# A change to a kernel

A Trainium2 kernel in raw Bass. Each change is traced through the code before it is run; then its result is given, and at the end why.

## The inputs

From the reference program:

~~~python
D_MODEL = 2048
BATCH = 1
SEQ = 256
DEPTH = 1
D_MIX = D_MODEL
D_POOL = D_MIX // 2
POOL_WINDOWS = (2, 4, 8, 16)
N_POOL_GROUPS = len(POOL_WINDOWS)
POOL_GROUP_DIM = D_POOL // N_POOL_GROUPS
D_GLA = D_MIX - D_POOL
GLA_HEADS = 4
GLA_DV = D_GLA // GLA_HEADS
GLA_DK_TOTAL = D_GLA // 2
GLA_DK = GLA_DK_TOTAL // GLA_HEADS
GLA_GATE_RANK = 16
GATE_LOGIT_NORMALIZER = 16.0
CHUNK = 64
D_IN = D_POOL + 2 * GLA_DK_TOTAL + 2 * D_GLA + GLA_GATE_RANK
D_FF = 5632
EPS = 1e-6
DEPTH_2 = 2
HEAD_DIM = 128
N_HEADS_A = D_MODEL // HEAD_DIM
N_KV_A = 4
ROT_DIM = HEAD_DIM // 4
IDX_HEADS = 16
IDX_DIM = 64
IDX_ROT = IDX_DIM // 4
TOPK_MAX = 256
N_HEADS_B = D_MODEL // HEAD_DIM
N_KV_B = 4
BLOCK_Q = 128
PLE_DIM = 256
ROPE_THETA = 500000.0
LN_EPS = 1e-5
N_A_LAYERS = DEPTH_2 // 2
N_B_LAYERS = DEPTH_2 - N_A_LAYERS
ALPHA = (2.0 * DEPTH_2) ** 0.25
BETA = (8.0 * DEPTH_2) ** -0.25
WIDTH_A = N_HEADS_A * HEAD_DIM
KVW_A = N_KV_A * HEAD_DIM
WIDTH_B = N_HEADS_B * HEAD_DIM
def setup_inputs(seed=0):
    out = dict(first_inputs(seed))
    for name, value in second_inputs(seed + 1).items():
        if name != "x":
            out[name + "_2"] = value
    return out
def setup_inputs(seed=0):
    import zlib
    import numpy as np
    out = dict(_drawn_inputs(seed))
    spreads = {}
    factors = {'ffn1_norm': 6.188,
     'mix_norm': 3.862,
     'b_alpha': 8.0,
     'gla_norm': 8.0,
     'ffn2_norm': 8.0,
     'final_norm': 3.204}
    for name, (base, spread) in spreads.items():
        noise = np.random.default_rng([zlib.crc32(name.encode()), seed]).standard_normal(out[name].shape)
        drawn = base * np.exp(spread * noise) if base else spread * noise
        out[name] = __import__('jax').numpy.asarray(drawn.astype(out[name].dtype))
    for name, factor in factors.items():
        out[name] = (out[name] * factor).astype(out[name].dtype)
    return out
~~~

## The kernel

This version passes the check below. Parts that the changes do not touch are left out, as marked.

~~~python
from contextlib import ExitStack
import numpy as np
import concourse.bass as bass
from concourse import mybir
F32 = mybir.dt.float32
F32R = mybir.dt.float32r
I32 = mybir.dt.int32
ALU = mybir.AluOpType
ACT = mybir.ActivationFunctionType
AX = mybir.AxisListType
P = 128
SEQ = 256
TT = SEQ // P
# ... lines 14 to 16 left out
NB = 512
HB = NB // 2
QB = 32
CH = 8
SPLIT = 4
# ... lines 22 to 27 left out
KVH, HD = 4, 128
# ... lines 29 to 61 left out
class Stage:
    def __init__(self, name, kind, n, tiles, pair, weights, width=NB):
        self.name, self.kind, self.n, self.tiles = name, kind, n, tiles
        self.pair, self.weights, self.width = pair, weights, width
        self.r0 = self.a0 = 0
        self.before = {}
# ... lines 68 to 71 left out
        self.turn0 = None
        self.after = None
    def chunk_tiles(self, c):
        if self.kind == "ple":
            return [c % 2]
        if self.tiles == KT:
            return [2 * c, 2 * c + 1]
        return [2 * c, 2 * c + 1] if c < 4 else [4 + c]
class Batch:
    def __init__(self, source, pair, kt, gain=None):
        self.source, self.pair, self.kt, self.gain = source, pair, kt, gain
        self.number = None
# ... lines 84 to 91 left out
def build(nc, A, out, upto=None):
    ctx = ExitStack()
    with ctx:
# ... lines 95 to 109 left out
        def sem(name):
            if name not in sems:
                sems[name] = ctx.enter_context(nc.semaphore(name))
            return sems[name]
# ... lines 114 to 125 left out
        at = overlaid([("tm", [P, TT, D], F32)], [("hid", [P, 2, TT, HB], F32), ("hidq", [P, 2, 4, 2, TT, QB], F32),
                                               ("hidf", [P, 2, 4, 2, TT, QB], F32)])
        tm, hid, hidq, hidf = at["tm"], at["hid"], at["hidq"], at["hidf"]
# ... lines 129 to 134 stand in the diff
        sg = sb("sg", [P, 2, TT, HB])
        sgw = sg[:, :, :, :].rearrange("p a t n -> p a (t n)")
        ae = overlaid([("band", [P, 4, TT, SEQ], F32), ("wpool", [P, 4, 2, SEQ], F32), ("ex", [P, TT, NB], F32)],
# ... lines 138 to 158 left out
        ident = const("ident")
# ... lines 160 to 169 left out
        turned_t, moved_t = (x[:, :, :, :, :, :].rearrange("p u f j t n -> p (u f j t n)").rearrange("p (f j t n) -> p f j t n", f=4, j=4, t=TT)
                             for x in (hidq, hidf))
        bank = [ctx.enter_context(nc.psum_tensor(f"bank{b}", [P, NB], F32)) for b in range(8)]
# ... lines 173 to 181 left out
        W = A
        stages = ffn("ffn1", W["ffn1_w_in"], W["ffn1_w_out"], "P", "Q")
# ... lines 184 to 205 left out
        if upto is not None:
            stages = stages[:[s.name for s in stages].index(upto) + 1]
        by_name = {s.name: s for s in stages}
# ... lines 209 to 214 left out
        def columns(buf, kt0=0):
            return lambda kt: [buf[:, t, (kt - kt0 + j) * P:(kt - kt0 + j + 1) * P] for j in range(2) for t in range(TT)]
        follows = {"ffn1_out2": ("P", "mix"), "mix_out": ("Q", "ffn2"), "ffn2_out2": ("Q", "final"), "gate0": ("P", None)}
        turned_blocks = 0
        for n, s in enumerate(stages):
            nxt = stages[n + 1] if n + 1 < len(stages) else None
            if s.name == "mix_out":
# ... lines 222 to 245 stand in the diff
        for s in stages:
            for b in s.ahead:
# ... lines 248 to 255 stand in the diff
                        for b in s.mid.get(c, []):
                            b.number, latest[b.pair, b.kt], n = n, n, n + 1
                    if c == 4:
                        for b in s.before.get(k, []):
                            b.number, latest[b.pair, b.kt], n = n, n, n + 1
                    if k == 0 and s.kind not in ("ffn_out", "ple") and s is not stages[0]:
                        s.need[c] = latest.get((s.pair, s.chunk_tiles(c)[-1] // 2 * 2), -1) + 1
        def batches_of(s, k, peeled):
            return list(s.before.get(k, [])) if peeled else []
# ... lines 265 to 271 stand in the diff
            if not peeled:
                return None
            if s.turn0 is not None and k >= behind:
                return s, k - behind
            if s.after is not None and k < behind - 1:
# ... lines 277 to 296 left out
        if "a_kv" in by_name:
# ... lines 298 to 304 left out
            for g in range(KVH):
                for name, m in (("qa0", 0), ("qa1", 1), ("l0", 2), ("l10", 3), ("l11", 0), ("pt0", 1), ("pt10", 2), ("pt11", 3),
                                ("oa0", 0), ("oa1", 1)):
                    plan(f"{name}_{g}", m)
        if "b_kv" in by_name:
# ... lines 310 to 317 stand in the diff
        freed_s = [sem(f"bank_freed_{b}") for b in range(8)]
        emitted = {b: 0 for b in range(8)}
        issued = [0]
        def use(name):
            b, n = uses[name]
            assert emitted[b] == n, name
            emitted[b] += 1
            if n:
                nc.tensor.wait_ge(freed_s[b], n)
            if b in (4, 5) and issued[0]:
                nc.tensor.wait_ge(t_done, issued[0])
            return bank[b]
        def filled(ins, name):
            ins.then_inc(full[uses[name][0]], 1)
# ... lines 332 to 337 left out
        def wait_freed(eng, name):
            b, n = uses[name]
            eng.wait_ge(freed_s[b], n + 1)
        landed = [sem(f"weights_landed_{c}") for c in range(CH)]
        hi_done, lo_done, chunk_used = sem("weights_hi_done"), sem("weights_lo_done"), sem("chunk_used")
        acc_free = sem("acc_free")
        t_full, t_hi, t_done = sem("transposed"), sem("operand_hi_done"), sem("operand_done")
        silu_done = sem("silu_done")
        hid_turned, hid_hi, hid_done = sem("hidden_turned"), sem("hidden_hi_done"), sem("hidden_done")
# ... lines 347 to 349 left out
        blk_turned, blk_stored, blk_moved, blk_hi, blk_done = sem("block_turned"), sem("block_stored"), sem("block_moved"), sem("block_hi_done"), sem("block_done")
        ident_in, const_in = sem("ident_in"), sem("const_in")
        LO0, USED0, FREE0, HID0 = CH, SPLIT, 2, 2
        def round_before(s, k):
            if k:
                return s.name, k - 1
            q = stages[stages.index(s) - 1]
            return q.name, q.n - 1
# ... lines 358 to 362 left out
        def angles(dve, link):
# ... lines 364 to 370 left out
            ang, turns, left = (trig[:, i, :, :] for i in range(3))
# ... lines 372 to 393 left out
        def gla_pe(pe, stage, k, c):
# ... lines 395 to 411 left out
            def chunk_states(n):
                t, half = n // 2, n % 2
# ... lines 414 to 526 left out
                act.copy(pair_hi["P"][:, kt:kt + 2, :], aq["pool_out"][:, kt:kt + 2, :]).then_inc(sem("pool_split_hi"), 1)
# ... lines 528 to 550 left out
        def gla_dve(dve, link, stage, k, c):
# ... lines 552 to 581 left out
            elif stage == "mix_gate" and k == 0 and c in (1, 2, 4):
                n = (1, 2, 4).index(c)
                for j in range(2):
# ... lines 585 to 587 left out
                    else:
                        wait_freed(dve, f"kv{n - 1}{j}")
                        t, half = n // 2, n % 2
# ... lines 591 to 599 left out
                dve.tensor_tensor(pair_lo["P"][:, kt:kt + 2, :], aq["pool_out"][:, kt:kt + 2, :],
                                  pair_hi["P"][:, kt:kt + 2, :].bitcast(F32), ALU.subtract).then_inc(sem("pool_split"), 1)
# ... lines 602 to 615 left out
        def attention_a_pe(pe, stage, k, c):
            proj, kt_, ikt = ap["a_proj"], ae["kt_a"], ae["ikt"]
# ... lines 618 to 695 left out
        def attention_a_act(act, stage, k, c):
            proj = ap["a_proj"]
# ... lines 698 to 747 left out
        def mixer_a_pool(pool):
            tail, proj = ae["index_tail"], ap["a_proj"]
# ... lines 750 to 765 left out
        def attention_a_dve(dve, link, stage, k, c):
            tail, isc, work, am, proj = ae["index_tail"], ae["isc"], ae["iwork"], ae["amask"], ap["a_proj"]
# ... lines 768 to 781 left out
            for n in index_step(stage, k, c):
                t, pair0, half = index_use(n)
# ... lines 784 to 796 left out
            turns = {("a_kv", 1, 2): (0, range(0, 4)), ("a_kv", 1, 4): (0, range(4, 8)), ("a_kv", 1, 6): (1, range(0, 3)),
# ... lines 798 to 853 left out
        def summed_parts(i):
            places = [aq["unit_qr"][:, n, :] for n in range(4)] + [ae["unit_er"][:, n, :] for n in range(5)]
            whole = 1 if i == 1 else 0
            return places[3 * i + 1 - whole], places[3 * i + whole], unit(i)[whole]
# ... lines 858 to 861 left out
        def attention_b_pe(pe, stage, k, c):
            proj = aq["b_proj"]
            g, before = group_of("b_q", "b_gate", stage, k), last_group(stage, k)
            if (stage, k, c) == ("b_q", 0, 1):
                pe.wait_ge(acc_free, by_name["b_kv"].a0 + 2 + FREE0)
                for t in range(TT):
                    b = use(f"kb{t}")
# ... lines 869 to 875 stand in the diff
                ntri, nones = (ab["signs_b"][:, n * P:(n + 1) * P] for n in range(2))
                for i in range(3):
                    b = use(f"fb{i}_{before}")
                    terms = [(ntri, part) for part in summed_parts(i)[:2]]
                    if i == 1:
                        terms += [(nones, part) for part in summed_parts(2)[:2]]
# ... lines 882 to 902 stand in the diff
                    b = use(f"ob{t}_{before}")
                    for i in range(4):
                        for st in range(t + 1):
# ... lines 906 to 911 stand in the diff
            if (stage, k, c) == ("b_q", 0, 1):
                for t in range(TT):
# ... lines 914 to 934 stand in the diff
                    for func, src, scale, bias in ((ACT.Abs, b[:, :], 1.0, 0.0), (ACT.Exp, a_, -1.0, 0.0), (ACT.Ln, a_, 1.0, 1.0)):
                        act.activation(a_, src, func, scale=scale, bias=bias).then_inc(sem("stick_log"), 1)
# ... lines 937 to 949 stand in the diff
                for n, i in enumerate((1, 0, 2)):
# ... lines 951 to 968 stand in the diff
            strict = const("strict").unsqueeze(1).to_broadcast([P, 4, P])
            def masked(dst, src, what):
                pool.tensor_tensor(dst.rearrange("p (a b) -> p a b", a=4), src.rearrange("p (a b) -> p a b", a=4),
                                   strict, ALU.mult).then_inc(sem(what), 1)
            for g in range(KVH):
# ... lines 974 to 989 left out
        def beside_dve(dve, link, stage, k, c):
            gla_dve(dve, link, stage, k, c)
            attention_a_dve(dve, link, stage, k, c)
            attention_b_dve(dve, link, stage, k, c)
        block = ctx.enter_context(nc.Block())
        @block.sync
        def _(sp):
            xv = A["x"].rearrange("a (t p) n -> p (a t) n", p=P)
# ... lines 998 to 1008 left out
            def store_block(s, k):
                sp.wait_ge(blk_turned, s.turn0 + k + 1)
                if s.turn0 + k:
                    sp.wait_ge(blk_done, s.turn0 + k)
                for q in range(4):
                    sp.dma_start(block_store[:, :, q, :].rearrange("f n r -> n f r"),
                                 s.turned[0][q * QB:(q + 1) * QB, :, :, :, :].rearrange("n f j t r -> n f (j t r)")).then_inc(blk_stored, 16)
            def move_block(s, k):
                sp.wait_ge(blk_stored, 64 * (s.turn0 + k + 1))
                sp.dma_start(s.turned[1][:, :, :, :, :].rearrange("p q j t r -> p q (j t r)"),
                             block_store[:, :, :, :].rearrange("f n q r -> (f n) q r")).then_inc(blk_moved, 16)
            for s in stages:
                w, k0, n0 = s.weights
                def load(k, u):
                    for c in range(CH):
                        tiles = s.chunk_tiles(c)
                        lo, n = k0 + tiles[0] * P, len(tiles) * P
                        if s is stages[0] and isinstance(k, int) and k == 0:
                            sp.dma_start(xfeat[:, 2 * c:2 * c + 2, :], xt[:, 2 * c:2 * c + 2, :]).then_inc(sem(f"x_in_{c}"), 16)
                        sp.wait_ge(lo_done, (s.r0 + k) * CH + (c + 1))
                        col = n0 + (c // 2) * NB if s.kind == "ple" else n0 + k * NB
                        for i in range(2):
                            if s.kind == "ffn_in":
                                src = w[lo:lo + n, i, bass.ds(n0 + k * HB, HB)].rearrange("(j p) f -> p j f", p=P)
                                dst = raw[:, c, 0:2, i * HB:(i + 1) * HB]
                            elif len(tiles) == 2:
                                src = w[lo + i * P:lo + (i + 1) * P, bass.ds(col, s.width)]
                                dst = raw[:, c, i, 0:s.width]
                            else:
# ... lines 1038 to 1046 stand in the diff
                        elif made:
                            move_hidden(*made)
                        block = turned_behind(s, k, isinstance(k, int), 2) if c in (3, 4) else None
# ... lines 1050 to 1055 left out
            for k in range(3):
                sp.wait_ge(acc_free, FREE0 + last.a0 + k + 1)
                sp.dma_start(view[:, :, k * NB:(k + 1) * NB], h[:, :, k * NB:(k + 1) * NB]).then_inc(sem("stored"), 16)
            for n, (t, w_) in enumerate(LAST_PIECES):
                sp.wait_ge(sem("last_out"), n + 1)
                cols_ = slice(3 * NB + w_.start, 3 * NB + w_.stop)
                sp.dma_start(view[:, t, cols_], h[:, t, cols_]).then_inc(sem("stored"), 16)
            sp.wait_ge(sem("stored"), 96)
        @block.gpsimd
        def _(pool):
            pool.memset(ident, 1.0).then_inc(sem("ident_ones"), 1)
            pool.wait_ge(sem("ident_ones"), 1)
            pool.affine_select(out=ident, in_=ident, pattern=[[-1, P]], compare_op=ALU.is_equal, fill=0.0, base=0,
                               channel_multiplier=1).then_inc(ident_in, 1)
            pool.wait_ge(chunk_used, CH + USED0)
            pool.dma_start(con[:, P:], A["consts"][:, P:]).then_inc(const_in, 16)
# ... lines 1072 to 1077 stand in the diff
            pool.dma_start(ae["band"][:, :, :, :], A["band"]).then_inc(sem("pool_in"), 16)
            pool.dma_start(ae["wpool"][:, :, :, :], A["w_pool"].rearrange("g (c p) d -> p g c d", p=P)).then_inc(sem("pool_in"), 16)
            if "a_index" in by_name:
                pool.wait_ge(chunk_used, by_name["mix_out"].r0 * CH + 1 + USED0)
                pool.dma_start(bc[:, 0, :], A["final_norm"].partition_broadcast(P)).then_inc(sem("final_in"), 16)
            if "a_kv" in by_name:
                mixer_a_pool(pool)
            for i, nm in enumerate(("a_out", "b_out")):
                if nm not in by_name:
# ... lines 1087 to 1092 stand in the diff
                    mixer_b_pool(pool)
        @block.tensor
        def _(pe):
            pe.sem_inc(chunk_used, USED0)
            def transposes(s, b, u):
                number, parity, pair, kt, gain = b.number, b.number % 2, b.pair, b.kt, b.gain
                dst = bank[4 + parity]
                issued[0] = number + 1
                if number >= 2:
                    pe.wait_ge(t_done, number - 1)
# ... lines 1103 to 1113 left out
            def middle_wait(s, k):
                pe.wait_ge(acc_free, s.a0 + k + FREE0)
            def multiply(s, k, u, c, dst, t_first, t_last, ts=range(TT)):
                tiles = s.chunk_tiles(c)
                if s is not stages[0] or not isinstance(k, int) or k or c:
                    pe.wait_ge(lo_done, (s.r0 + k) * CH + (c + 1 + LO0))
# ... lines 1120 to 1145 left out
            for s in stages:
                def round_(k, u):
                    peeled = isinstance(k, int)
                    if s.kind != "ple":
                        pe.wait_ge(acc_free, s.a0 + k + 1)
                    dst = [acc_par(s, u, t) for t in range(TT)]
                    tiles = [kt for c in range(CH) for kt in s.chunk_tiles(c)]
                    for c in range(CH):
# ... lines 1154 to 1162 left out
                        if s.kind == "ple":
                            j = c // 2
                            dst = [acc(s.a0 + j, t) for t in range(TT)]
                            if c % 2 == 0:
                                pe.wait_ge(acc_free, s.a0 + j + 1)
                        if peeled and k == 0:
                            if s.after is not None and c % 2 == 0 and c < 6:
# ... lines 1170 to 1178 stand in the diff
                            elif s.kind == "ple":
                                pe.wait_ge(p_done, 1 if s.name == "ple0" else 2)
                            elif s.need[c]:
                                pe.wait_ge(t_done, s.need[c])
                        if s is last and k == s.n - 1 and c >= SPLIT:
                            if c == SPLIT:
                                for t in range(TT):
                                    for c_ in range(SPLIT, CH):
                                        ins = multiply(s, k, u, c_, dst, tiles[0], tiles[-1], (t,))
                                        if t:
                                            ins.then_inc(chunk_used, 1)
# ... lines 1190 to 1193 left out
                        ins.then_inc(chunk_used, 1)
# ... lines 1195 to 1198 left out
        def _(act):
# ... lines 1200 to 1202 left out
            def split_hi(s, k, c, n):
                act.wait_ge(landed[c], (s.r0 + k) * 32 + 32)
                act.wait_ge(chunk_used, (s.r0 + k) * CH + (c + 1))
                w = s.width
                if s is stages[0] and isinstance(k, int) and k == c == 0:
                    act.copy(whi[:, c, 0, 0:w], raw[:, c, 0, 0:w]).then_inc(first_hi, 1)
# ... lines 1209 to 1217 left out
            def p_split_hi(s):
                act.wait_ge(sem("p_in"), 16 * (1 if s.name == "a_out" else 2))
                act.copy(pair_hi["E"][:, :, :], ae["ptm"][:, :, :]).then_inc(p_hi_done, 1)
            normed = [0]
            def operand_hi(s, b, u):
                number, parity, pair, kt, gain = b.number, b.number % 2, b.pair, b.kt, b.gain
                act.wait_ge(t_full, number + 1)
                src = bank[4 + parity]
                dst = pair_hi[pair]
                if isinstance(gain, tuple):
# ... lines 1228 to 1234 left out
                    act.copy(dst[:, kt:kt + 2, :], scaled.rearrange("p (j n) -> p j n", j=2)).then_inc(t_hi, 1)
                elif gain is None:
                    act.copy(dst[:, bass.ds(kt, 2), :], src[:, :].rearrange("p (j n) -> p j n", j=2)).then_inc(t_hi, 1)
# ... lines 1238 to 1242 left out
            def hidden_hi(s, k, u):
                act.wait_ge(hid_moved[u], moved_by(s, k, u))
                for j in range(2):
                    ins = act.copy(pair_hi[s.hid_pair][:, k * 2 + j, :].rearrange("p (t q n) -> p t q n", t=TT, q=4),
                                   hidf[:, u, :, j, :, :].rearrange("p q t n -> p t q n"))
# ... lines 1248 to 1253 stand in the diff
                    src = s.turned[1][:, :, j, :, :].rearrange("p q t n -> p t q n")
                    if s.turn_gain is None:
                        ins = act.copy(dst, src)
                    else:
                        ins = act.activation(dst, src, ACT.Copy, scale=vec[:, s.turn_gain + kt:s.turn_gain + kt + 1])
                ins.then_inc(blk_hi, 1)
            squared = [0]
            def squares(blk):
# ... lines 1262 to 1264 left out
                for t in range(TT):
                    ins = act.activation(sgw[:, t, :], h[:, t, blk * NB:(blk + 1) * NB], ACT.Square,
# ... lines 1267 to 1274 stand in the diff
                act.activation(std, ssq, ACT.Sqrt, bias=eps_c, scale=1.0 / D).then_inc(sem("root_done"), 1)
                act.wait_ge(sem("rstd_done"), n + 1)
            def evacuate(s, k, u):
                peeled = isinstance(k, int)
                pair = [acc_par(s, u, t) for t in range(TT)]
# ... lines 1280 to 1285 left out
                elif s.name in ("ffn1_out2", "mix_out", "ffn2_out2"):
                    act.wait_ge(acc_free, full_at + FREE0)
                    squares(k)
                elif s.kind == "narrow":
                    sums_done(act, s, k)
                    w = s.width
                    act.copy((ab["rt"] if s.name == "mix_decay" else ae["ikt"])[0:w, :], pair[0][0:w, 0:SEQ]).then_inc(acc_free, 1)
                elif s.kind == "project":
# ... lines 1294 to 1299 left out
                    ins.then_inc(acc_free, 1)
                elif s is last and k == s.n - 1:
                    act.wait_ge(acc_free, full_at - 1 + FREE0)
                    act.wait_ge(sem("last_first_half"), 1)
                    act.activation(sgw[:, 0, :], pair[0][:, :], ACT.Sigmoid).then_inc(sem("last_gate"), 1)
                    sums_done(act, s, k)
                    for half in range(2):
                        w_ = slice(half * HB, (half + 1) * HB)
                        act.activation(sgw[:, 1, w_], pair[1][:, w_], ACT.Sigmoid).then_inc(sem("last_gate"), 1)
                elif s.kind in ("gate", "head_gate"):
                    sums_done(act, s, k)
                    act.wait_ge(acc_free, full_at - 1 + FREE0)
# ... lines 1312 to 1325 left out
            def ple_out(s, j):
                act.wait_ge(acc_free, s.a0 + j + FREE0)
                act.wait_ge(chunk_used, s.r0 * CH + 2 * (j + 1) + USED0)
                for t in range(TT):
                    ins = act.copy(tm[:, t, j * NB:(j + 1) * NB], acc(s.a0 + j, t)[:, :])
                ins.then_inc(acc_free, 1)
            def first_half(s, k, peeled):
                for c in range(4):
# ... lines 1334 to 1341 stand in the diff
                            operand_hi(s, b, 0)
                    if isinstance(k, int) and k == 0:
                        for b in (s.ahead if c == 0 else []) + ([] if s.late or s.kind == "gate" else s.mid.get(c - 2, [])):
# ... lines 1345 to 1353 left out
            s0 = stages[0]
            act.wait_ge(sem("gains_in"), 16)
            first_half(s0, 0, True)
            for n, s in enumerate(stages):
                nxt = stages[n + 1] if n + 1 < len(stages) else None
                def second_half(k, u):
# ... lines 1360 to 1362 left out
                    for c in range(4, CH):
# ... lines 1364 to 1368 left out
                        if s.kind == "ple" and c == 4:
                            ple_out(s, 0)
                            act.wait_ge(sem("mean_var_done"), 1 if s.name == "ple0" else 2)
# ... lines 1372 to 1379 stand in the diff
                        operand_hi(s, b, u)
                    if s.kind == "ln_out" and k == 1:
# ... lines 1382 to 1406 left out
        def _(dve):
            dve.sem_inc(lo_done, LO0)
# ... lines 1409 to 1412 left out
            def link(ins):
# ... lines 1414 to 1431 left out
                    ins = dve.scalar_tensor_tensor(pair_lo["P"][:, kt, :], xfeat[:, kt, :], vec[:, kt:kt + 1],
                                                   pair_hi["P"][:, kt, :].bitcast(F32), ALU.mult, ALU.subtract)
# ... lines 1434 to 1438 left out
            def operand_lo(s, b, u):
                number, parity, pair, kt, gain = b.number, b.number % 2, b.pair, b.kt, b.gain
                dve.wait_ge(t_hi, number + 1)
                src, hi_, lo_ = bank[4 + parity], pair_hi[pair], pair_lo[pair]
# ... lines 1443 to 1445 left out
                elif gain is None:
                    dve.tensor_tensor(lo_[:, bass.ds(kt, 2), :], src[:, :].rearrange("p (j n) -> p j n", j=2),
                                      hi_[:, bass.ds(kt, 2), :].bitcast(F32), ALU.subtract).then_inc(t_done, 1)
                else:
# ... lines 1450 to 1453 left out
                    ins.then_inc(t_done, 1)
            def hidden_lo(s, k, u):
                dve.wait_ge(hid_hi, s.hid0 + k + 1)
                for j in range(2):
                    hi_, lo_ = (pair[s.hid_pair][:, k * 2 + j, :].rearrange("p (t q n) -> p t q n", t=TT, q=4)
                                for pair in (pair_hi, pair_lo))
                    ins = dve.tensor_tensor(lo_, hidf[:, u, :, j, :, :].rearrange("p q t n -> p t q n"), hi_.bitcast(F32), ALU.subtract)
                ins.then_inc(hid_done, 1)
            def block_lo(s, k):
                dve.wait_ge(blk_hi, s.turn0 + k + 1)
                for j in range(4):
                    kt = 4 * k + j
                    hi_, lo_ = (pair[s.turn_pair][:, kt, :].rearrange("p (t q n) -> p t q n", t=TT, q=4)
# ... lines 1467 to 1471 left out
                    for t in range(TT):
                        ins = dve.scalar_tensor_tensor(lo_[:, t, :, :], src[:, t, :, :], vec[:, s.turn_gain + kt:s.turn_gain + kt + 1],
                                                       hi_[:, t, :, :].bitcast(F32), ALU.mult, ALU.subtract)
                ins.then_inc(blk_done, 1)
            def turn_block(s, k):
# ... lines 1477 to 1483 stand in the diff
                dve.tensor_reduce(ssq, parts, AX.X, ALU.add).then_inc(sem("sumsq_done"), 1)
                dve.wait_ge(sem("root_done"), n + 1)
                dve.reciprocal(rstd, std).then_inc(sem("rstd_done"), 1)
                dve.wait_ge(sem("rstd_done"), n + 1)
            def evacuate(s, k, u):
                pair = [acc_par(s, u, t) for t in range(TT)]
                at_ = s.a0 + k + 1
                if s.kind == "ffn_in":
# ... lines 1492 to 1495 left out
                    ins.then_inc(acc_free, 1)
                    dve.wait_ge(acc_free, at_ + FREE0)
# ... lines 1498 to 1501 left out
                elif s.kind in ("ffn_out", "mix_out", "ln_out"):
# ... lines 1503 to 1510 left out
                    ins.then_inc(acc_free, 1)
# ... lines 1512 to 1522 left out
                elif s.kind == "gate":
# ... lines 1524 to 1543 left out
                    ins.then_inc(acc_free, 1)
# ... lines 1545 to 1558 left out
            def first_half(s, k, peeled):
                for c in range(4):
# ... lines 1561 to 1565 left out
                    if s.kind == "gate" and isinstance(k, int) and k == c == 0:
                        for b in stages[stages.index(s) - 1].mid[5]:
                            operand_lo(s, b, 0)
                    if isinstance(k, int) and k == 0:
                        for b in (s.ahead if c == 0 else []) + ([] if s.late or s.kind == "gate" else s.mid.get(c - 2, [])):
                            operand_lo(s, b, 0)
                    block = turned_behind(s, k, isinstance(k, int), 2) if c == 3 else None
                    if block:
                        block_lo(*block)
                    if peeled and s.r0 + k:
                        beside_dve(dve, link, *round_before(s, k), c + 4)
                if s.kind == "gate" and isinstance(k, int) and k == 0:
                    for b in s.mid[0] + s.mid[1]:
                        operand_lo(s, b, 0)
            dve.memset(sgw[:, :, :], 0.0).then_inc(sem("zeros_done"), 1)
            dve.memset(eps_c, EPS)
            dve.memset(lneps_c, LN_EPS).then_inc(sem("cleared"), 1)
            dve.memset(vrow[:, :], 1.0).then_inc(sem("ones_done"), 1)
            s0 = stages[0]
            dve.wait_ge(sem("gains_in"), 16)
            first_half(s0, 0, True)
            for n, s in enumerate(stages):
                nxt = stages[n + 1] if n + 1 < len(stages) else None
                if s.name == "mix_out":
                    gla_heads_out(dve, 1)
                def round_(k, u):
# ... lines 1592 to 1601 left out
                    for c in range(4, CH):
# ... lines 1603 to 1609 left out
                            norm_block(PLE.index(s.name), 1)
                        if peeled:
# ... lines 1612 to 1619 stand in the diff
                    if made:
                        hidden_lo(*made)
# ... lines 1622 to 1662 left out
~~~

## The check

Each version is built for the chip and then run in the instruction-level simulator with its race detector on. The run must end, and the outputs must be finite and agree with the reference within bounds. A version can fail by a data race, a semaphore race, a deadlock, NaN or inf, wrong values, a read of memory that it has not written, or a refusal by the build. The simulator fills memory that was never written with NaN and refuses most reads of bytes that still belong to an earlier tile. The race detector takes semaphore waits and drains, with what follows from them, as order. Queue order serves between TensorE's matmuls and transposes, except in the row-tile case below; on another engine it does not order a compute instruction's write after an earlier compute instruction's read, whatever the distance. It also counts as data races, when nothing orders them, two engines on one PSUM bank and 32-partition quadrant, reads included; two matmuls from different row tiles of one tiling mode into one bank and quadrant; and two Pool instructions in which different Q7 cores both read or both write the same 16 partitions, the cores being counted from each operand's start partition. A wait on an engine's compute instruction covers its earlier compute instructions. Most reads of SBUF or PSUM bytes last written under another tensor's name are refused, padding included.

## Change 1, to the kernel above

~~~diff
--- before.py
+++ after.py
@@ -129,6 +129,7 @@
         ab = overlaid([("bc", [P, 2, D], F32)],
                       [("pooled", [P, 2, 2, SEQ], F32), ("walpha", [P, NB], F32),
                        ("rt", [P, SEQ], F32), ("rtm", [P, TT, 16], F32)],
+                      [("turned_b", [P, 4, 4, TT, QB], F32), ("moved_b", [P, 4, 4, TT, QB], F32)],
                       [("pad_b", [P, 2048], F32), ("unit_b", [P, 3, NB], F32), ("signs_b", [P, 2 * P], F32R)],
                       [("prob0", [P, 4, P], F32), ("prob1", [P, 4, SEQ], F32), ("probt", [P, 3, NB], F32)])
         bc = ab["bc"]
@@ -222,24 +223,21 @@
                 made = [Batch(columns(tm, 8), "P", kt, "gla") for kt in range(8, KT, 2)]
                 s.mid, s.late = {3: made[:2], 4: made[2:3], 5: made[3:]}, True
             if s.kind == "head_gate" and nxt:
-                for k, blocks in ((2, (0, 1)), (3, (2,)), (4, (3,))):
-                    where = s.before if k < s.n else nxt.before
-                    where.setdefault(k % s.n, []).extend(
-                        Batch(columns(tm), nxt.pair, 4 * blk + 2 * j) for blk in blocks for j in range(2))
+                s.turn0, s.turn_pair, s.turn_gain, nxt.after = turned_blocks, nxt.pair, None, s
+                turned_blocks += s.n - 1
+                s.turned, s.turn_from = (ab["turned_b"], ab["moved_b"]), tm
+                nxt.before.setdefault(0, []).extend(Batch(columns(tm), nxt.pair, 4 * (s.n - 1) + 2 * j) for j in range(2))
             if s.kind == "gate":
                 made = [Batch(columns(h), s.pair, kt, ("norm", int(s.name[-1]))) for kt in range(0, KT, 2)]
                 stages[n - 1].mid = {5: made[:2]}
                 s.mid = {c: made[c + 2:c + 3] for c in range(CH - 2)}
             if s.kind == "ffn_in" and nxt:
                 s.hid_pair, nxt.hid_of = nxt.pair, s
-                nxt.last_hid = Batch(lambda kt, u=(s.n - 1) % 2: [hid[:, u, t, j * P:(j + 1) * P] for j in range(2) for t in range(TT)],
-                                     nxt.pair, 2 * (s.n - 1))
-                nxt.before.setdefault(0, []).append(nxt.last_hid)
             if s.name in follows and nxt:
                 pair, gain = follows[s.name]
                 s.turn0, s.turn_pair, s.turn_gain, nxt.after = turned_blocks, pair, GAIN[gain] if gain else None, s
                 turned_blocks += s.n - 1
-                s.turned = (ae["turned_e"], ae["moved_e"]) if s.kind == "gate" else (turned_t, moved_t)
+                s.turned, s.turn_from = (ae["turned_e"], ae["moved_e"]) if s.kind == "gate" else (turned_t, moved_t), h
                 nxt.before.setdefault(0, []).extend(
                     Batch(columns(h), pair, 4 * (s.n - 1) + 2 * j, s.turn_gain) for j in range(2))
         n, turns, hids, moves, latest = 0, 0, 0, [0, 0], {}
@@ -248,8 +246,8 @@
                 b.number, latest[b.pair, b.kt], n = n, n, n + 1
             if s.kind == "ffn_in":
                 s.turned0, s.hid0, s.moved0 = turns, hids, list(moves)
-                turns, hids = turns + s.n, hids + s.n - 1
-                moves = [moves[0] + s.n // 2, moves[1] + s.n // 2 - 1]
+                turns, hids = turns + s.n, hids + s.n
+                moves = [m + s.n // 2 for m in moves]
             for k in range(s.n):
                 for c in range(CH):
                     if k == 0:
@@ -265,7 +263,7 @@
         def hidden_behind(s, k, u, peeled, behind):
             if s.kind == "ffn_in" and not (peeled and k < behind):
                 return s, k - behind, (u - behind) % 2
-            if s.kind == "ffn_out" and peeled and k < behind - 1:
+            if s.kind == "ffn_out" and peeled and k < behind:
                 return s.hid_of, s.hid_of.n - behind + k, (s.hid_of.n - behind + k) % 2
             return None
         def turned_behind(s, k, peeled, behind):
@@ -310,8 +308,8 @@
             for t in range(TT):
                 plan(f"kb{t}", t)
             for g in range(KVH + 1):
-                for name, m, back in (("fb0", 3, 1), ("fb1", 0, 1), ("fb2", 1, 1), ("qb0", 0, 0), ("qb1", 1, 0),
-                                      ("zb0", 0, 0), ("zb1", 1, 0), ("zb2", 2, 0), ("ob0", 2, 1), ("ob1", 3, 1)):
+                for name, m, back in (("qb0", 0, 0), ("qb1", 1, 0), ("fb0", 2, 1), ("fb1", 3, 1), ("fb2", 0, 1),
+                                      ("zb0", 1, 0), ("zb1", 2, 0), ("zb2", 3, 0), ("ob0", 0, 1), ("ob1", 1, 1)):
                     if 0 <= g - back < KVH and (back or g < KVH):
                         plan(f"{name}_{g - back}", m)
         full = [sem(f"bank_full_{b}") for b in range(8)]
@@ -869,7 +867,14 @@
                     for i in range(4):
                         ins = pe.transpose(b[:, i * P:(i + 1) * P], proj[:, t, BK + i * P:BK + (i + 1) * P], ident)
                     filled(ins, f"kb{t}")
-            if before is not None and c == 1:
+            if g is not None and c == 1:
+                pe.wait_ge(acc_free, by_name["b_q"].a0 + g + 1 + FREE0)
+                for t in range(TT):
+                    b = use(f"qb{t}_{g}")
+                    for i in range(4):
+                        ins = pe.transpose(b[:, i * P:(i + 1) * P], proj[:, t, g * NB + i * P:g * NB + (i + 1) * P], ident)
+                    filled(ins, f"qb{t}_{g}")
+            if before is not None and c == 2:
                 pe.wait_ge(sem("signs_done"), 1)
                 pe.wait_ge(sem("summed_split"), 3 * before + 3)
                 wait_freed(pe, f"zb1_{before}")
@@ -882,21 +887,14 @@
                     for n, (signs, part) in enumerate(terms):
                         ins = pe.matmul(b[:, :], signs, part, start=(n == 0), stop=(n == len(terms) - 1))
                     filled(ins, f"fb{i}_{before}")
-            if g is not None and c == 2:
-                pe.wait_ge(acc_free, by_name["b_q"].a0 + g + 1 + FREE0)
-                for t in range(TT):
-                    b = use(f"qb{t}_{g}")
-                    for i in range(4):
-                        ins = pe.transpose(b[:, i * P:(i + 1) * P], proj[:, t, g * NB + i * P:g * NB + (i + 1) * P], ident)
-                    filled(ins, f"qb{t}_{g}")
-            if g is not None and c == 3:
+            if g is not None and c == 4:
                 for i in range(3):
                     t, st = PAIRS[i]
                     wait_freed(pe, f"kb{st}")
                     wait_freed(pe, f"qb{t}_{g}")
                     filled(pe.matmul(use(f"zb{i}_{g}")[:, :], proj[:, st, BK + g * P:BK + (g + 1) * P],
                                      proj[:, t, g * NB:(g + 1) * NB], start=True, stop=True), f"zb{i}_{g}")
-            if before is not None and c == 6:
+            if before is not None and c == 7:
                 pe.wait_ge(sem("weights_masked"), 2 * before + 2)
                 pe.wait_ge(sem("stick_exp"), 3 * before + 3)
                 for t in range(TT):
@@ -906,6 +904,13 @@
                             ins = pe.matmul(b[:, i * P:(i + 1) * P], weight(t + st, before)[:, i * P:(i + 1) * P],
                                             proj[:, st, BV + before * P:BV + (before + 1) * P], start=(st == 0), stop=(st == t))
                     filled(ins, f"ob{t}_{before}")
+        def split_summed(act, g, i):
+            if i == 1:
+                wait_freed(act, f"zb1_{g}")
+            else:
+                act.wait_ge(sem("softplus_masked"), 2 * g + i // 2 + 1)
+            hi_, _, whole = summed_parts(i)
+            act.copy(hi_, whole).then_inc(sem("summed_hi"), 1)
         def attention_b_act(act, stage, k, c):
             proj = aq["b_proj"]
             g, before = group_of("b_q", "b_gate", stage, k), last_group(stage, k)
@@ -914,21 +919,23 @@
                     release(act.copy(proj[:, t, BK:BK + NB], take(act, f"kb{t}")[:, :]), f"kb{t}")
                 act.wait_ge(acc_free, by_name["gate0"].a0 + by_name["gate0"].n + FREE0)
                 act.copy(ab["signs_b"][:, :], con[:, CONST["ntri"] * P:(CONST["nones"] + 1) * P]).then_inc(sem("signs_done"), 1)
-            if g is not None and c == 2:
+            if g is not None and c == 1:
                 for t in range(TT):
                     release(act.activation(proj[:, t, g * NB:(g + 1) * NB], take(act, f"qb{t}_{g}")[:, :], ACT.Copy,
                                            scale=float(HD) ** -0.5), f"qb{t}_{g}")
             if c == 1 and (g is not None or before is not None):
                 act.preload_act_table_set("natural_log_exp_and_others")
-            if before is not None and c == 2:
+            if before is not None and c == 0:
+                split_summed(act, before, 2)
+            if before is not None and c == 3:
                 for i in range(3):
                     wait_freed(act, f"fb{i}_{before}")
                     x = weight(i, before)
                     act.activation(x, x, ACT.Exp).then_inc(sem("stick_exp"), 1)
             if g is None:
                 return
-            if c in (3, 4):
-                for i in ((0, 1), (2,))[c - 3]:
+            if c in (4, 5):
+                for i in ((0, 1), (2,))[c - 4]:
                     n = 3 * (3 * g + i)
                     a_ = unit(i)[0]
                     b = take(act, f"zb{i}_{g}")
@@ -937,13 +944,8 @@
                         n += 1
                         act.wait_ge(sem("stick_log"), n)
             if c == 7:
-                for i in (1, 0, 2):
-                    if i == 1:
-                        wait_freed(act, f"zb1_{g}")
-                    else:
-                        act.wait_ge(sem("softplus_masked"), 2 * g + i // 2 + 1)
-                    hi_, _, whole = summed_parts(i)
-                    act.copy(hi_, whole).then_inc(sem("summed_hi"), 1)
+                for i in (1, 0):
+                    split_summed(act, g, i)
         def attention_b_dve(dve, link, stage, k, c):
             g, before = group_of("b_q", "b_gate", stage, k), last_group(stage, k)
             if before is not None and c == 0:
@@ -951,18 +953,18 @@
                     dve.wait_ge(sem("summed_hi"), 3 * before + n + 1)
                     hi_, lo_, whole = summed_parts(i)
                     dve.tensor_tensor(lo_, whole, hi_.bitcast(F32), ALU.subtract).then_inc(sem("summed_split"), 1)
-            if before is not None and c == 1:
+            if before is not None and c == 2:
                 for i in range(3):
                     x = weight(i, before)
                     release(dve.tensor_tensor(x, x, take(dve, f"fb{i}_{before}")[:, :], ALU.add), f"fb{i}_{before}")
-            if g is not None and c in (4, 5):
-                for i in ((0, 1), (2,))[c - 4]:
+            if g is not None and c in (5, 6):
+                for i in ((0, 1), (2,))[c - 5]:
                     lo_, sp_ = unit(i)
                     dve.wait_ge(sem("stick_log"), 3 * (3 * g + i) + 3)
                     b = take(dve, f"zb{i}_{g}")
                     link(dve.scalar_tensor_tensor(sp_, b[:, :], 0.0, lo_, ALU.max, ALU.add))
                     release(dve.tensor_tensor(weight(i, g), b[:, :], sp_, ALU.subtract), f"zb{i}_{g}")
-            if before is not None and c == 6:
+            if before is not None and c == 7:
                 for t in range(TT):
                     release(dve.tensor_copy(tm[:, t, before * NB:(before + 1) * NB], take(dve, f"ob{t}_{before}")[:, :]), f"ob{t}_{before}")
         def mixer_b_pool(pool):
@@ -1038,9 +1040,10 @@
                                 src = w[lo:lo + P, bass.ds(col + i * HB, HB)]
                                 dst = raw[:, c, 0, i * HB:(i + 1) * HB]
                             sp.dma_start(dst, src).then_inc(landed[c], 16)
-                        if s is stages[0] and isinstance(k, int) and k == 0:
-                            x_ = slice(c * HB, (c + 1) * HB)
-                            sp.dma_start(h[:, :, x_], xv[:, :, x_]).then_inc(sem(f"tokens_in_{c}"), 16)
+                        if s is stages[0] and isinstance(k, int) and k == 0 and c == CH - 1:
+                            for blk in range(4):
+                                x_ = slice(blk * NB, (blk + 1) * NB)
+                                sp.dma_start(h[:, :, x_], xv[:, :, x_]).then_inc(sem(f"tokens_in_{blk}"), 16)
                         made = hidden_behind(s, k, u, isinstance(k, int), 2) if c in (3, 4) else None
                         if made and c == 3:
                             store_hidden(*made)
@@ -1072,6 +1075,7 @@
             pool.dma_start(posi[:, :], A["positions_2"].rearrange("a (t p) -> p (a t)", p=P),
                            allow_slow_non_contiguous=True).then_inc(sem("pos_in"), 16)
             pool.dma_start(lnv[:, :, :, :], A["ln_columns"].rearrange("p (i j k) -> p i j k", i=2, j=2)).then_inc(sem("norm_columns_in"), 16)
+            pool.wait_ge(chunk_used, 4 * CH + USED0)
             pool.wait_ge(sem("bias_rows"), 1)
             pool.dma_start(ab["walpha"][0:16, :], A["w_alpha"]).then_inc(sem("pool_in"), 16)
             pool.dma_start(ab["walpha"][BIAS:BIAS + 1, :], A["b_alpha"]).then_inc(sem("pool_in"), 16)
@@ -1087,6 +1091,7 @@
                     continue
                 attention_done(pool, nm)
                 pool.dma_start(ae["ptm"][:, :, :], A["p_t"][i].rearrange("(k p) n -> p k n", p=P)).then_inc(sem("p_in"), 16)
+                pool.wait_ge(blk_done, by_name[("a_gate", "b_gate")[i]].turn0 + 3)
                 pool.dma_start(bc[:, 0, :], A["ln_g_2"][i].partition_broadcast(P)).then_inc(sem(f"ln_in_{i}"), 16)
                 pool.dma_start(bc[:, 1, :], A["ln_b_2"][i].partition_broadcast(P)).then_inc(sem(f"ln_in_{i}"), 16)
                 if i == 0 and "b_kv" in by_name:
@@ -1170,9 +1175,7 @@
                                 pe.wait_ge(blk_done, s.after.turn0 + c // 2 + 1)
                             if s.name == "mix_out" and c < 4:
                                 pe.wait_ge(sem("pool_split"), c + 1)
-                            if s.kind == "ffn_out" and s.chunk_tiles(c)[-1] // 2 == s.hid_of.n - 1:
-                                pe.wait_ge(t_done, s.last_hid.number + 1)
-                            elif s.kind == "ffn_out":
+                            if s.kind == "ffn_out":
                                 pe.wait_ge(hid_done, s.hid_of.turned0 + s.chunk_tiles(c)[-1] // 2 + 1 + HID0)
                             elif s is stages[0]:
                                 pe.wait_ge(x_done, c + 1)
@@ -1248,6 +1251,9 @@
                 ins.then_inc(hid_hi, 1)
             def block_hi(s, k):
                 act.wait_ge(blk_moved, 16 * (s.turn0 + k + 1))
+                if s.name == "b_gate" and k == 0:
+                    for t in range(TT):
+                        wait_freed(act, f"ob{t}_{KVH - 1}")
                 for j in range(4):
                     kt = 4 * k + j
                     dst = pair_hi[s.turn_pair][:, kt, :].rearrange("p (t q n) -> p t q n", t=TT, q=4)
@@ -1267,8 +1273,7 @@
                                          accum_out=parts[:, t, blk:blk + 1])
                 ins.then_inc(sem("squares_done"), 1)
             def x_squares(blk):
-                for half in range(2):
-                    act.wait_ge(sem(f"tokens_in_{2 * blk + half}"), 16)
+                act.wait_ge(sem(f"tokens_in_{blk}"), 16)
                 squares(blk)
             def root(n):
                 act.wait_ge(sem("sumsq_done"), n + 1)
@@ -1334,8 +1339,8 @@
                     if s is stages[0] and isinstance(k, int) and k == 0:
                         x_split_hi(c)
                     split_hi(s, k, c, 1 if s.kind == "ple" else 2)
-                    if s is stages[0] and isinstance(k, int) and k == c == 1:
-                        x_squares(3)
+                    if s is stages[0] and isinstance(k, int) and k == 1 and c < 3:
+                        x_squares(c + 1)
                     if s.kind == "gate" and isinstance(k, int) and k == 0 and c < 2:
                         ple_out(stages[stages.index(s) - 1], c + 2)
                         for b in stages[stages.index(s) - 1].mid[5] if c == 0 else []:
@@ -1372,8 +1377,8 @@
                             act.activation(std, mv[:, :, 1], ACT.Sqrt, bias=lneps_c).then_inc(sem("ln_root_done"), 1)
                         if s.kind == "ple" and c == 6:
                             ple_out(s, 1)
-                        if s is s0 and peeled and k == 0 and c > 4:
-                            x_squares(c - 5)
+                        if s is s0 and peeled and k == 0 and c == CH - 1:
+                            x_squares(0)
                         if peeled:
                             beside_act(act, s.name, k, c - 4)
                     for b in batches_of(s, k, peeled):
@@ -1477,7 +1482,7 @@
                 dve.wait_ge(acc_free, s.a0 + k + 1 + FREE0)
                 for t in range(TT):
                     ins = dve.transpose(s.turned[0][:, :, :, t, :].rearrange("p f j n -> p j f n"),
-                                        h[:, t, k * NB:(k + 1) * NB].rearrange("p (j f n) -> p j f n", j=4, f=4))
+                                        s.turn_from[:, t, k * NB:(k + 1) * NB].rearrange("p (j f n) -> p j f n", j=4, f=4))
                 ins.then_inc(blk_turned, 1)
             def rms(n):
                 dve.wait_ge(sem("squares_done"), 4 * n + 4)
@@ -1612,8 +1617,6 @@
                             beside_dve(dve, link, s.name, k, c - 4)
                     for b in batches_of(s, k, peeled):
                         operand_lo(s, b, u)
-                        if s.kind == "ffn_out" and b is s.last_hid:
-                            dve.sem_inc(hid_done, 1)
                     if s.kind == "ln_out" and k == 1:
                         p_split_lo(s)
                     made = hidden_behind(s, k, u, peeled, 1)
~~~

### Trace

**Step 1. Inventory, in diff order.**
- `ab`: new overlay group `turned_b`, `moved_b`, F32, 4·4·2·32·4 = 4096 bytes per partition each, over `bc`, `pad_b`, `prob*`.
- `head_gate`: `Batch` transposes of `tm` for blocks 0 to 2 become block turns (`turn0`, `turned`, `turn_from`, `after`). Block 3 stays as batches in `nxt.before[0]`.
- `ffn_in`: `last_hid` goes. `follows` stages gain `turn_from = h`.
- `hids` and `moves` now count all `s.n` blocks; `hidden_behind` uses `k < behind`.
- `plan` for b: new order and banks for `qb, fb, zb, ob`.
- `attention_b_pe`: `qb` c 2→1, `fb` 1→2, `zb` 3→4, `ob` 6→7.
- `attention_b_act`: `split_summed` with i=2 moved to the next round's c=0; `qb` c=1, Exp c=3, `zb` c=4,5.
- `attention_b_dve`: `fb` c=2, `zb` c=5,6, `ob` c=7.
- SP: tokens come as four loads, `tokens_in_0..3`.
- Pool: wait on `chunk_used` before `walpha`; wait on `blk_done` before the `bc` gains.
- PE: `ffn_out` waits only on `hid_done`.
- ACT: `block_hi` of `b_gate`, k=0, waits for `ob{t}_3` to be freed; `x_squares` retimed.
- DVE: `turn_block` reads `s.turn_from`; the `sem_inc(hid_done, 1)` for `last_hid` is removed.

**Step 2. The overlay.** `turned_b` and `moved_b` take 8192 bytes. `bc` is 2·2048·4 = 16384, so there is no growth. `pad_b` is also 8192, so `unit_b` starts after both and the live b-layer units are not overlapped. In the a layer the bytes coincide with `prob0`, `prob1` and part of `probt`. The lines placing their last accesses are left out.

**Step 3. Bank plan for b against emission.** Iteration g plans qb0:0, qb1:1, fb0:2, fb1:3, fb2:0 (g-1), zb0:1, zb1:2, zb2:3, ob0:0, ob1:1 (g-1).
PE emits `qb` at c=1, `fb` at 2, `zb` at 4 and `ob` at 7, the same order, with `kb` ahead of `qb` in the c=1 code. The assertion `emitted[b] == n` therefore holds.
Frees in a middle trip: fb2 (m=0) needs qb0, freed by ACT at c=1; zb1 (m=2) needs fb0, freed by DVE at c=2; ob1 (m=1) needs zb0, freed by DVE at c=5, before c=7. This closes.

**Step 4. Which round handles which group?** PE at c=1 has `pe.wait_ge(acc_free, by_name["b_q"].a0 + g + 1 + FREE0)`, the count after the evacuation of round g. Does this run inside PE's round g?
ACT's `split_hi` waits `chunk_used >= (r0+k)*8 + c + 1`, with 4 added at the start, so the split of chunk c runs about four PE chunks ahead. The printed `beside_act(act, s.name, k, c - 4)` therefore pairs with PE chunk c-4 of the same round. At chunk 1 of round g the accumulator is unfinished, so a wait for its evacuation there could never pass.
Hence g = k-1: (b_q,1)→0, (b_q,2)→1, (b_q,3)→2, (b_gate,0)→3. The name list `group_of("b_q", "b_gate", …)` and the `kb` work at (b_q,0,1) agree.
`before` is the previous round's g: the plan puts `fb_{g-1}` beside `qb_g`, and `split_summed(act, before, 2)` at c=0 completes what c=7 began. So (b_gate,0) has before=2, and (b_gate,1) has g None and before=3. `ob0_3` and `ob1_3` belong to (b_gate, 1, c=7).

**Step 5. Units in the new timing.** Does ACT's Abs into `unit(2)[0]` (c=5, group g) overrun the DVE read of that buffer for the previous group (c=0)? ACT takes `zb2_g`; PE filled it at c=4, after waiting `summed_split >= 3*before + 3` at c=2. The DVE read comes before that increment. The chain closes the write after read, including ACT's own copy at c=0.

**Step 6. Where does DVE release `ob_3`?** `first_half(s, k, peeled)` runs, for c in 0..3, `beside_dve(dve, link, *round_before(s, k), c + 4)`. Work at (b_gate,1,7) is thus done in `first_half(b_gate, 2)` at c=3. In that same iteration, earlier in the code:
`block = turned_behind(s, k, isinstance(k, int), 2) if c == 3 else None`, then `block_lo(*block)`.
With k=2, behind=2 and `s.turn0` now set for the head gate, `turned_behind` gives (b_gate, 0). Before the change `turn0` was None here and this call did nothing.

**Step 7. What does `block_lo(b_gate, 0)` wait for?** `dve.wait_ge(blk_hi, s.turn0 + k + 1)`, that is turn0+1. Only `block_hi` raises `blk_hi`, once per block, so the increment to turn0+1 must come from `block_hi(b_gate, 0)`. That now begins:
`if s.name == "b_gate" and k == 0: for t in range(TT): wait_freed(act, f"ob{t}_{KVH - 1}")`
`wait_freed` asks for `freed_s[b] >= n+1`, the release of exactly that use. The release is the DVE's `release(dve.tensor_copy(tm[...], take(dve, f"ob{t}_{before}")...))` under `before is not None and c == 7`.

**Step 8. Can any other path break the circle?** DVE at `first_half(b_gate,2)`, c=3 waits `blk_hi`; ACT in `block_hi` waits for the free count of `ob0_3`; that count needs the DVE copy placed after `block_lo` in the DVE stream. These are `ob`'s last planned uses, so no later use can supply the count, and the waits are blocking on each queue. With the old c == 6 the copy would have run at c=2, one iteration before the wait. PE may finish both `ob_3` matmul groups, but that does not help. ACT's exact place for `block_hi` is among left-out lines; wherever it stands, its wait depends on the same DVE copy. The circle has two links and no exit.

**Step 9. The same question for the a layer.** `block_hi` has no `ob` wait for `a_gate`, so this circle is absent there. Whether `oa` reads of `a_proj` end before pair writes rests on left-out lines.

**Step 10. Hidden blocks.** `hids + s.n` matches the removal of `last_hid` and its `sem_inc`. With `k < behind`, the ffn_out round 0 handles block n-1 at behind=1, and rounds 0 and 1 handle n-2 and n-1 at behind=2. DVE `hidden_lo` lifts `hid_done` for each block, matching PE's unified wait. No fault appears in the printed lines.

**Step 11. Tokens and pool waits.** `tokens_in_{blk}` is raised by 16 once per block, and `x_squares(0)` runs at k=0, c=7, the others at k=1, c=0..2: four blocks, each once. The Pool wait `blk_done >= turn0 + 3` is met for layer a by the `block_lo` of block 2 in the first round of `a_out`. For layer b it is never reached, as a consequence of step 8.

**Step 12. Weighing.** The possible `prob*` or `a_proj` overlap is unproved. The DVE/ACT circle at `b_gate` round 2 holds on every schedule, given the group mapping forced by the `acc_free` wait. The forecast is that the run stops there with DVE on `blk_hi` and ACT on the bank-freed semaphore of `ob0_3`.

Verdict before the run: it deadlocks (chance of passing: 6 in 100).

### Result

The version deadlocked.

~~~text
DeadlockException: Deadlock detected!
simulate(): machine quiescent with 52 timeline(s) still parked — deadlock:
  core 0 I-14791: parked on SemWait { wait: SyncWait { sync_type: semaphore, id: 125, ant_name: Some("weights_lo_done"), wait_mode: sem_ge_imm, wait_value: Some(901), wait_reg: None }, receive_overhead_ns: 29 }
  core 
~~~

## Trying a fix

Steps 6 to 8 found it. The sole printed wait, `weights_lo_done` 901, fits PE at chunk 4 of absolute round 111, starved by DVE stopped after chunk 3; the cut message does not name the engine. ACT needs PE's `ob` reads finished, not DVE's copy.

~~~diff
--- before.py
+++ after.py
@@ -1254,5 +1254,6 @@
                 if s.name == "b_gate" and k == 0:
                     for t in range(TT):
-                        wait_freed(act, f"ob{t}_{KVH - 1}")
+                        b, n = uses[f"ob{t}_{KVH - 1}"]
+                        act.wait_ge(full[b], n + 1)
                 for j in range(4):
                     kt = 4 * k + j
~~~

`filled` raises `full[b]` once per planned use, so count n+1 means PE has finished that `ob` group and its reads of `proj` and the weights. ACT then releases `block_lo`, and DVE reaches its copy. PE's group needs only earlier ACT, DVE and Pool work. The remaining risk is a second fault in layer a, in the overlaid `prob` tiles or `a_proj`, or in left-out lines. Chance of passing: 77 in 100.

The patched version passed the check.

The run confirms that ACT need only wait for PE's `ob` groups; it is a simulator result, as the patched version was not run on a chip. The patch cures the circle and gives up no part of the change, since the guarded reads are PE's. That DVE stopped after chunk 3, and that the group needs only earlier work, rests partly on left-out lines. Another place, untested, is the DVE copy, moved back to c=6.

## Why change 1 failed

Queues run in order and a wait blocks everything behind it, so an engine must not wait on work that itself depends on a later instruction of the same queue. This follows from the code. Before the change the head gate's `turn0` was None, so no `block_lo` stood before the `ob` copy, which was also one step earlier. A chip would hang too (not run); the hang page of the Trainium skill lists an unsatisfiable set of semaphore waits as a cause.

The trace in hindsight. The forecast was right, and by the real cause. Steps 6 to 8 decided it. The bank order, the hidden-block counts and the token counts recount correctly. The group mapping in step 4 was inferred, since `group_of` and `last_group` are left out; the deadlock and the passing one-wait repair fit it. Steps 2 and 9 left open whether the overlay's `prob*` bytes or the `oa` reads race. The patched version keeps those lines and passed, so in the simulator that doubt is settled; for the chip it is not run.

To carry over. When a change adds a wait on one engine for another engine's release, or shifts such a release to a later place, list both engines' instructions in emission order up to the wait and the release. Check that nothing before the release waits, directly or through a third engine, for work that the waiting engine does only after its wait; a wait for its earlier work is harmless. Then ask whose accesses the new wait guards, and wait for those.
